# A change to a kernel

A Trainium2 kernel in Tile. Each change is traced through the code before it is run; then its result is given, and at the end why.

## The inputs

From the reference program:

~~~python
D_MODEL = 1024
BATCH = 1
SEQ = 512
DEPTH = 2
HEAD_DIM = 64
N_Q_HEADS = 8
N_KV_HEADS = 2
GQA_GROUP = N_Q_HEADS // N_KV_HEADS
WINDOW = 128
ROPE_THETA = 10000.0
RET_HEADS = 4
RET_QK_DIM = 128
RET_V_DIM = 2 * RET_QK_DIM
RET_CHUNK = 128
RET_THETA = 10000.0
D_FF = 4 * D_MODEL
EPS = 1e-6
ATT_Q = N_Q_HEADS * HEAD_DIM
ATT_KV = N_KV_HEADS * HEAD_DIM
RET_QK = RET_HEADS * RET_QK_DIM
RET_V = RET_HEADS * RET_V_DIM
SPLIT_SIZES = (ATT_Q, ATT_KV, ATT_KV, RET_QK, RET_QK, RET_V, RET_V, D_MODEL, D_MODEL)
W_IN = sum(SPLIT_SIZES)
SPLIT_POINTS = tuple(int(v) for v in np.cumsum(SPLIT_SIZES)[:-1])
kernel_name = "hybrid_swa_sink_retention_gated"
_drawn_inputs = setup_inputs
def setup_inputs(seed: int = 0) -> dict:
    key = jax.random.key(seed)
    ks = jax.random.split(key, 12)
    f32 = jnp.float32
    def nrm(k, shape, fan_in):
        return jax.random.normal(k, shape, f32) * (fan_in ** -0.5)
    return {
        "x": jax.random.normal(ks[0], (BATCH, SEQ, D_MODEL), f32),
        "g_mix": 1.0 + 0.05 * jax.random.normal(ks[1], (DEPTH, D_MODEL), f32),
        "w_in": nrm(ks[2], (DEPTH, D_MODEL, W_IN), D_MODEL),
        "sinks": 0.5 * jax.random.normal(ks[3], (DEPTH, N_Q_HEADS), f32),
        "w_a": nrm(ks[4], (DEPTH, ATT_Q, D_MODEL), ATT_Q),
        "w_b": nrm(ks[5], (DEPTH, RET_V, D_MODEL), RET_V),
        "w_out": nrm(ks[6], (DEPTH, D_MODEL, D_MODEL), D_MODEL),
        "g_mlp": 1.0 + 0.05 * jax.random.normal(ks[7], (DEPTH, D_MODEL), f32),
        "w_up": nrm(ks[8], (DEPTH, D_MODEL, D_FF), D_MODEL),
        "w_down": nrm(ks[9], (DEPTH, D_FF, D_MODEL), D_FF),
        "g_final": 1.0 + 0.05 * jax.random.normal(ks[10], (D_MODEL,), f32),
    }
def setup_inputs(seed=0):
    import zlib
    import numpy as np
    out = dict(_drawn_inputs(seed))
    spreads = {}
    factors = {'sinks': 7.584}
    for name, (base, spread) in spreads.items():
        noise = np.random.default_rng([zlib.crc32(name.encode()), seed]).standard_normal(out[name].shape)
        drawn = base * np.exp(spread * noise) if base else spread * noise
        out[name] = __import__('jax').numpy.asarray(drawn.astype(out[name].dtype))
    for name, factor in factors.items():
        out[name] = (out[name] * factor).astype(out[name].dtype)
    return out
~~~

## The kernel

This version passes the check below. Parts that the changes do not touch are left out, as marked.

~~~python
from contextlib import ExitStack
from functools import partial
import numpy as np
import concourse.bass as bass
import concourse.tile as tile
from concourse import mybir
from concourse._compat import with_exitstack
from concourse.masks import make_identity
F32 = mybir.dt.float32
F32R = mybir.dt.float32r
AF = mybir.ActivationFunctionType
ALU = mybir.AluOpType
AX = mybir.AxisListType
PSUM = bass.MemoryType.PSUM
P = 128
T = 512
D = 1024
KD = D // P
DEPTH = 2
NB = T // P
HEAD_DIM = 64
N_Q = 8
N_KV = 2
RET_HEADS = 4
RET_QK = 128
RET_V = 256
D_FF = 4096
EPS = 1e-6
MASKED = -3.0e38
O_Q = 0
O_K = O_Q + N_Q * HEAD_DIM
O_V = O_K + N_KV * HEAD_DIM
O_RQ = O_V + N_KV * HEAD_DIM
O_RK = O_RQ + RET_HEADS * RET_QK
O_RV = O_RK + RET_HEADS * RET_QK
O_RG = O_RV + RET_HEADS * RET_V
O_GA = O_RG + RET_HEADS * RET_V
O_GB = O_GA + D
N_IN = 46
UNIT = 1024
WARM = 10
PACE = 0.8
DEEP = 3
DELAY = 2
ASIDE = 48
FIRST_WIDE, LAST_WIDE = 6, 32
BETWEEN = (0, 2, 4, 5)
PARKED = ((("w_b", 0), ("w_b", 2), ("w_out", 6), ("w_up", 4), ("w_up", 6), ), (("w_b", 0), ("w_b", 2), ("w_out", 6), ("w_up", 4), ("w_up", 6), ))
PAIR_US, PLAIN_US = 2.45, 5.45
THREE = ()
BY_DMA = (
# ... lines 52 to 58 left out
H = T // 2
CROSSED = (0, 1, 4, 5, 2, 3, 6, 7)
def paired_rows(layer):
    return 6 if layer in THREE else 4
def unit_order(layer):
    def plain(name, *at):
        return [(name, i) for i in range(*at)]
    def pairs(src, *firsts):
        return [("pair", j, part, src) for j in firsts for part in range(4)]
# ... lines 68 to 82 left out
def mlp_sequence():
    seq = [("first", 0, 0), ("pair", 0, 2), ("pair", 0, 3)]
    for q in range(3):
        for i in range(4):
            seq += [("down", q, i), ("pair", q + 1, i)]
    return seq + [("last", 3, 0)]
def wide(chunk):
    return FIRST_WIDE <= chunk < LAST_WIDE
class Slots:
    def __init__(self, tiles):
        self.free = [[(t, i) for i in range(4)] for t in tiles]
    def one(self):
        part = [f for f in self.free if 0 < len(f) < 4]
        f = min(part, key=len) if part else next(f for f in self.free if f)
        return f.pop(0)
    def four(self):
        i = next(i for i, f in enumerate(self.free) if len(f) == 4)
        got, self.free[i] = self.free[i], []
        return got[0][0], got
    def give(self, *slots):
        for s in slots:
            own = [f for f in self.free if f and f[0][0] is s[0]]
            if own:
                own[0].append(s)
            else:
                next(f for f in self.free if not f).append(s)
def view(slot):
    return slot[0][:, slot[1], :]
@with_exitstack
def decoder(ctx, tc, xT, x_first, w_in, w_a, w_b, w_out, w_up, w_down, tables, decay, band, triangles, g_last, out):
    nc = tc.nc
    weights = {"w_in": w_in, "w_a": w_a, "w_b": w_b, "w_out": w_out, "w_up": w_up, "w_down": w_down}
    const = ctx.enter_context(tc.tile_pool(name="const", bufs=1))
    wpool = ctx.enter_context(tc.tile_pool(name="wpool", bufs=3))
    tmp = ctx.enter_context(tc.tile_pool(name="tmp", bufs=6))
    small = ctx.enter_context(tc.tile_pool(name="small", bufs=6))
    dram = ctx.enter_context(tc.tile_pool(name="dram", bufs=1, space=bass.MemoryType.DRAM))
    ps_mm = ctx.enter_context(tc.tile_pool(name="ps_mm", bufs=5, space=PSUM))
    ps_aux = ctx.enter_context(tc.tile_pool(name="ps_aux", bufs=3, space=PSUM))
    def f32(ap):
        return ap.bitcast(F32)
    def temp(name="t"):
        return tmp.tile([P, T], F32, tag="t", name=name)
    def big(name, dtype=F32):
        return tmp.tile([P, 2, T], dtype, tag="big", name=name, bufs=7)
    def bank(pool, name):
        return pool.tile([P, T], F32, tag=pool.name, name=name)
    n_gain, n_sink = 2 * DEPTH * KD, DEPTH * N_Q
    little_x = const.tile([P, P + KD * T], F32, name="x")
# ... lines 132 to 136 left out
    slots = Slots([const.tile([P, 4, T], F32R, name=f"r{i}") for i in range(14)])
    spill, aside = (dram.tile([P, KD, T], F32, name=n) for n in ("spill", "aside"))
    order = [(layer, *u) for layer in range(DEPTH) for u in unit_order(layer)]
    raws, parts, homes = {}, {}, []
    state = {"next": 0, "loaded": 0, "split": 0}
    def halves(i):
        return (slice(0, UNIT // 2), slice(UNIT // 2, UNIT)) if i < 3 else (slice(0, UNIT),)
    last_low = []
    def raw_tile():
        return wpool.tile([P, UNIT], F32, tag="raw", name="raw")
    x_next = [1]
    def load_x():
        k = x_next[0]
        x_next[0] += 1
        nc.sync.dma_start(x[:, k, :], xT[:, k, :])
    def load_until(n):
        while state["loaded"] < min(n, len(order)):
# ... lines 154 to 157 left out
            else:
                raws[i] = raw_tile()
                for at in halves(i):
                    queue = nc.scalar if i == 0 and at.start == 0 else nc.sync
                    load = queue.dma_start(raws[i][:, at], weights[name][layer, j][:, at]).ins
                    if queue is nc.sync:
# ... lines 164 to 166 left out
            state["loaded"] += 1
            if by_dma and by_dma[0][0] <= starts[i]:
                with tc.issue_after(last_load[0]):
                    add_up(*by_dma.pop(0)[1:])
    LEFT, RIGHT = slice(0, UNIT // 2), slice(UNIT // 2, UNIT)
    made = [(layer, *at) for layer, own in enumerate(PARKED) for at in own] + [(layer, *at) for _, layer, at in BY_DMA]
    park = {at: dram.tile([P, 4, T], F32, name="sums_%d_%s_%d" % at) for at in made}
    def is_parked(i):
        return order[i][1] == "pair" and (order[i][0], order[i][4], order[i][2]) in park
    starts, last_load = [0.0], []
    for u in order:
        starts.append(starts[-1] + (PAIR_US if u[1] == "pair" else PLAIN_US))
    by_dma = list(BY_DMA)
    def add_up(layer, at):
        src, j = at
        one, two = (weights[src][layer, j + a] for a in range(2))
        s = [park[layer, src, j][:, n, :] for n in range(4)]
        nc.sync.dma_start(s[0], two[:, RIGHT])
        nc.sync.dma_start(s[2], two[:, RIGHT])
        nc.gpsimd.dma_start(s[0], two[:, LEFT], accum_op=ALU.add)
        nc.gpsimd.dma_start(s[2], one[:, LEFT], accum_op=ALU.add)
        nc.gpsimd.dma_start(s[1], s[0])
        nc.gpsimd.dma_start(s[1], one[:, LEFT], accum_op=ALU.add)
        nc.gpsimd.dma_start(s[3], s[1])
        nc.gpsimd.dma_start(s[3], one[:, RIGHT], accum_op=ALU.add)
    def load_part(i):
        layer, _, j, part, src = order[i]
        one, two = (weights[src][layer, j + a] for a in range(2))
        if is_parked(i):
            sums = park[layer, src, j]
            raws[i] = raw_tile()
            sides = ((one[:, LEFT], sums[:, 0, :]), (sums[:, 1, :], one[:, RIGHT]), (sums[:, 2, :], sums[:, 3, :]), (two[:, LEFT],))
            for side, part_of in zip((LEFT, RIGHT), sides[part]):
                last_load[:] = [nc.sync.dma_start(raws[i][:, side], part_of).ins]
            return
# ... lines 202 to 206 left out
        elif part == 1:
            raws[i] = big("raw2").rearrange("p a t -> p (a t)")
            nc.sync.dma_start(raws[i][:, RIGHT], one[:, RIGHT])
    def raws_ahead(layer, src, j):
        two = [big("ahead").rearrange("p a t -> p (a t)") for _ in range(2)]
        for b, w in enumerate(two):
            nc.sync.dma_start(w, weights[src][layer, j + b])
        return two
    def sums_ahead(at, two):
        w1, w2 = two
        s1 = temp("ahead1")
        nc.vector.tensor_tensor(s1, w2[:, RIGHT], w2[:, LEFT], ALU.add)
        nc.vector.tensor_tensor(w2[:, RIGHT], w1[:, LEFT], w2[:, RIGHT], ALU.add)
        nc.vector.tensor_tensor(w1[:, LEFT], s1, w1[:, LEFT], ALU.add)
        nc.vector.tensor_tensor(w1[:, RIGHT], w1[:, RIGHT], w1[:, LEFT], ALU.add)
        for n, part in enumerate((s1, w1[:, LEFT], w2[:, RIGHT], w1[:, RIGHT])):
            nc.sync.dma_start(park[at][:, n, :], part)
    def add_part(i):
# ... lines 225 to 231 left out
        elif part == 2:
            raws[i] = big("raw3").rearrange("p a t -> p (a t)")
            w1, w2, z2 = raws[i - 2], raws[i + 1], raws[i - 1]
            nc.vector.tensor_tensor(raws[i][:, LEFT], w1[:, LEFT], w2[:, RIGHT], ALU.add)
            nc.vector.tensor_tensor(raws[i][:, RIGHT], z2[:, RIGHT], z2[:, LEFT], ALU.add)
    def split_until(n):
        while state["split"] < min(n, len(order)):
            i = state["split"]
            load_until(i + 3)
            paired = order[i][1] == "pair"
            if paired and not is_parked(i):
                add_part(i)
            raw = raws[i]
            if homes and i >= len(order) - len(homes):
                home = homes[len(order) - 1 - i]
                hi, lo = (home[:, 2 * a : 2 * a + 2, :].rearrange("p a t -> p (a t)") for a in range(2))
            else:
                first = (ASIDE, ASIDE) if paired else (0, 0)
                if paired and order[i][4] == "w_up" and wide(order[i][2]):
                    first = (ASIDE, 0)
                hi, lo = (
                    wpool.tile([P, UNIT + P], F32R, tag=n, name=n)[:, a : a + UNIT] for n, a in zip(("hi", "lo"), first)
                )
            for at in (LEFT,) if paired and order[i][3] == 3 else halves(i):
                if i == 0 and at.start == 0:
                    nc.vector.tensor_copy(hi[:, at], raw[:, at])
                else:
                    nc.scalar.activation(hi[:, at], raw[:, at], AF.Copy)
                last_low[:] = [nc.vector.tensor_tensor(lo[:, at], raw[:, at], f32(hi[:, at]), ALU.subtract).ins]
            raws.pop(i - 3 if paired and not is_parked(i) else i, None)
            parts[i] = (hi, lo)
            state["split"] += 1
    def unit(name, layer):
        i = state["next"]
        assert order[i][:2] == (layer, name), (order[i], layer, name)
        state["next"] += 1
        split_until(i + 3)
        return parts.pop(i)
# ... lines 270 to 272 left out
    ones = const.tile([P, P], F32R, name="ones")
# ... lines 274 to 277 left out
    for _ in range(WARM):
        nc.tensor.matmul(warm.rearrange("p (a b) -> p a b", b=P), ones, ones.unsqueeze(1).broadcast_to([P, 4, P]), start=True, stop=True)
    mask = const.tile([P, 2 * P], F32, name="mask")
    nc.sync.dma_start(mask, band)
    nc.sync.dma_start(keep, triangles)
    ident = const.tile([P, P], F32, name="ident")
# ... lines 284 to 289 left out
    def products(ps, pairs, start, stop, resume=False):
        n = len(pairs)
        for i, ((ah, al), (bh, bl)) in enumerate(pairs):
            more = {"skip_group_check": True} if resume else {}
            nc.tensor.matmul(ps, ah, bh, start=start and i == 0, stop=False, **more)
            nc.tensor.matmul(ps, ah, bl, start=False, stop=False, **more)
            nc.tensor.matmul(ps, al, bh, start=False, stop=stop and i == n - 1, **more)
    def split(hi, lo, src, scale=None):
        if scale is None:
            nc.scalar.activation(hi, src, AF.Copy)
            nc.vector.tensor_tensor(lo, src, f32(hi), ALU.subtract)
        else:
            nc.scalar.activation(hi, src, AF.Copy, scale=scale)
            nc.vector.scalar_tensor_tensor(lo, src, scale, f32(hi), ALU.mult, ALU.subtract)
    xs, x_homes = [], []
    def new_input():
        x_homes[:] = [slots.four() for _ in range(KD // 2)]
        xs[:] = [(x_homes[k // 2][0][:, k % 2, :], x_homes[k // 2][0][:, 2 + k % 2, :]) for k in range(KD)]
    def old_input():
        for t in x_homes:
            slots.give(*t[1])
    background = []
    credit = [0.0]
    def advance(rate=1.0):
        credit[0] += rate
        while credit[0] >= 1.0:
            credit[0] -= 1.0
            while background:
                try:
                    next(background[0])
                    break
                except StopIteration:
                    background.pop(0)
    def drain():
        while background:
            advance()
    def chunk(name, layer, moving, evacuate, rate=1.0):
        hi, lo = unit(name, layer)
        n = len(moving)
        ps = bank(ps_mm, "mm")
        pairs = [((hi[:, k * P : (k + 1) * P], lo[:, k * P : (k + 1) * P]), moving[k]) for k in range(n)]
        advance(rate)
        products(ps, pairs[: n // 2], True, False)
        advance(rate)
        products(ps, pairs[n // 2 :], False, True)
        evacuate(ps)
    def group(name, layer, moving, evacuates, meanwhile=None):
        banks = [bank(ps_mm, "mm") for _ in range(4)]
        for u in range(4):
            hi, lo = unit(name, layer)
            for j in range(2):
                k = 2 * u + j
                for c, ps in enumerate(banks):
                    cols = slice(j * T + c * P, j * T + (c + 1) * P)
                    products(ps, [((hi[:, cols], lo[:, cols]), moving[k])], k == 0, k == KD - 1)
            if meanwhile and u in meanwhile:
                meanwhile[u]()
        return [partial(evacuate, ps) for ps, evacuate in zip(banks, evacuates)]
    def all_of(steps):
        for step in steps:
            step()
    def two_chunks(name, layer, moving, evacuates):
        banks = [bank(ps_mm, "mm") for _ in range(2)]
        for u in range(2):
            hi, lo = unit(name, layer)
            for j in range(4):
                k = 4 * u + j
                for c, ps in enumerate(banks):
                    cols = slice((2 * j + c) * P, (2 * j + c + 1) * P)
                    products(ps, [((hi[:, cols], lo[:, cols]), moving[k])], k == 0, k == KD - 1)
        for ps, evacuate in zip(banks, evacuates):
            evacuate(ps)
    def square_sum(acc, src, first):
        if first:
            nc.scalar.activation(acc, src, AF.Square)
        else:
            sq = temp("sq")
            nc.scalar.activation(sq, src, AF.Square)
            nc.vector.tensor_tensor(acc, acc, sq, ALU.add)
    def sum_parts(acc, folded=True):
        sh = tmp.tile([P, T], F32R, tag="sh", name="sh", bufs=1)
        if folded:
            upper, lower = slice(0, P // 2), slice(P // 2, P)
            rest = temp("rest")[upper, :]
            nc.scalar.activation(rest, acc[lower, :], AF.Copy)
            nc.vector.tensor_tensor(rest, rest, acc[upper, :], ALU.add)
            split(sh[upper, :], sh[lower, :], rest)
            return [sh]
        sl = tmp.tile([P, T], F32R, tag="sl", name="sl", bufs=1)
        split(sh, sl, acc)
        return [sh, sl]
    def inverse_rms_apart(both, n, dest):
        ps = bank(ps_aux, "ssq")
        for i, part in enumerate(both):
            nc.tensor.matmul(ps, ones, part, start=i == 0, stop=i == len(both) - 1)
        own = temp("own")[:, :P]
        for b in range(NB):
            rows, cols = slice(32 * b, 32 * b + 32), slice(b * P, (b + 1) * P)
            nc.scalar.activation(own[rows, :], ps[rows, cols], AF.Sqrt, bias=eps[rows, :], scale=1.0 / n)
        nc.vector.reciprocal(own, own)
        row = dram.tile([NB, P], F32, tag="row", name="row", bufs=2)
        nc.sync.dma_start(row, own[0 : P : P // NB, :])
        nc.sync.dma_start(dest, row.rearrange("b t -> (b t)").unsqueeze(0).broadcast_to([P, T]))
    def inverse_rms_halved(both, n, dest):
        ps = bank(ps_aux, "ssq")
        for i, part in enumerate(both):
            nc.tensor.matmul(ps, ones, part, start=i == 0, stop=i == len(both) - 1)
        own = temp("own")[:, : T // 2]
        sides = [(slice(a * P // 2, (a + 1) * P // 2), slice(a * T // 2, (a + 1) * T // 2)) for a in range(2)]
        for rows, cols in sides:
            nc.scalar.activation(own[rows, :], ps[rows, cols], AF.Sqrt, bias=eps[rows, :], scale=1.0 / n)
        nc.vector.reciprocal(own, own)
        for rows, cols in sides:
            for there, _ in sides:
                nc.scalar.activation(dest[there, cols], own[rows, :], AF.Copy)
    def inverse_rms(both, n, dest):
        ps = bank(ps_aux, "ssq")
        for i, part in enumerate(both):
            nc.tensor.matmul(ps, ones, part, start=i == 0, stop=i == len(both) - 1)
        nc.scalar.activation(dest, ps, AF.Sqrt, bias=eps, scale=1.0 / n)
        nc.vector.reciprocal(dest, dest)
    acc_of = {}
    def scaled_input(k, which):
        split(*xs[k], x[:, k, :], gain[:, which * KD + k : which * KD + k + 1])
    def squared_input(k, which):
        if k == 0:
            acc_of[which] = tmp.tile([P, T], F32, tag="acc", name="acc", bufs=1)
        square_sum(acc_of[which], x[:, k, :], k == 0)
    class Rms:
        def __init__(self, which, folded):
            self.which, self.folded = which, folded
        def prepare(self):
            self.parts = sum_parts(acc_of.pop(self.which), self.folded)
        def finish(self):
            self.value = tmp.tile([P, T], F32, tag="rstd", name="rstd", bufs=2)
            (inverse_rms if self.folded else inverse_rms_halved)(self.parts, D, self.value)
    def end(layer, uT):
        homes.extend(slots.four()[0] for _ in range(4))
        gains = [temp("gains") for _ in range(2)]
        for f in range(2):
            nc.sync.dma_start(gains[f], g_last[:, f * T : (f + 1) * T])
        two = [big("x0") for _ in range(2)]
        x0 = [two[b // 2][:, b % 2, :] for b in range(NB)]
        sums = [small.tile([P, 8], F32, tag="st", name="st") for _ in range(NB)]
        def turned(f, b, at=slice(0, T)):
            pt = bank(ps_aux, "xT")[:, : at.stop - at.start]
            for i, c in enumerate(range(at.start // P, at.stop // P)):
                nc.tensor.transpose(pt[:, i * P : (i + 1) * P], x[:, 4 * f + c, b * P : (b + 1) * P], ident)
            return pt
        def multiply(ps, k, b, weights, start, stop, resume=False, at=slice(0, T)):
            hi, lo = weights
            cols, rows = slice((k % 2) * T + at.start, (k % 2) * T + at.stop), slice(b * P, (b + 1) * P)
            products(ps, [(tuple(m[:, rows] for m in uT[k]), (hi[:, cols], lo[:, cols]))], start, stop, resume)
# ... lines 443 to 445 left out
        for u in range(4):
            weights = unit("w_down", layer)
            split_until(state["next"] + 2 + u)
            for j in range(2):
                k = 2 * u + j
                for b, ps in enumerate(banks):
                    multiply(ps, k, b, weights, k == 0, k == KD - 1)
        H = T // 2
        steps = [(b, at) for b in range(NB) for at in ((slice(0, T),) if b < NB - 1 else (slice(0, H), slice(H, T)))]
        def seeded(b, at):
            ps = bank(ps_mm, "mm")[:, : at.stop - at.start]
            nc.scalar.activation(ps, turned(1, b, at), AF.Copy)
            return ps
# ... lines 459 to 466 left out
        for i, (b, at) in enumerate(steps):
# ... lines 468 to 490 left out
    def layer_body(layer):
        g_mix, g_mlp = 2 * layer, 2 * layer + 1
        rms_mix, rms_mlp = Rms(g_mix, True), Rms(g_mlp, False)
        def rstd():
            return rms_mix.value
        def forms_home():
            t = slots.four()
            form = t[0].rearrange("p a (b t) -> p (a b) t", t=H).rearrange("p (j k s) t -> p j k s t", k=2, s=2)
            return t, form
        def sum_input(by_form, b, ks):
            (b11, b12), (b21, b22) = ((t[:, :, :H], t[:, :, H:]) for t in b)
            f = [big("sums").rearrange("p a (b t) -> p (a b) t", t=H) for _ in range(2)]
            t1, t2, t3, t4 = f[0][:, 0:2, :], f[0][:, 2:4, :], f[1][:, 0:2, :], f[1][:, 2:4, :]
            def parts_of_forms(j):
                t = by_form[2 * (j // 2) + ks // 2]
                return [t[:, :, :, s, :] for s in range(2)]
            nc.vector.tensor_tensor(t1, b12, b11, ALU.subtract)
            nc.vector.tensor_tensor(t2, b22, t1, ALU.subtract)
            split(*parts_of_forms(0), f[0].rearrange("p (j k) t -> p j k t", k=2), -1.0)
            nc.vector.tensor_tensor(t3, b22, b12, ALU.subtract)
            nc.vector.tensor_tensor(t4, t2, b21, ALU.subtract)
            split(*parts_of_forms(2), f[1].rearrange("p (j k) t -> p j k t", k=2))
        def scaled_pair(ks, which):
            b = [big("xg") for _ in range(2)]
            for part, g in ((0, ks), (1, ks + 4)):
                for i in range(2):
                    col = which * KD + g + i
                    nc.scalar.activation(b[part][:, i, :], x[:, g + i, :], AF.Copy, scale=gain[:, col : col + 1])
            return b
        def form_of(by_form):
            return lambda j: [by_form[2 * (j // 2) + k // 2][:, j % 2, k % 2, :, :] for k in range(4)]
        def block(half, tokens):
            at = slice(tokens * H, tokens * H + H)
            return [x_homes[k // 2][0][:, k % 2 :: 2, at] for k in range(4 * half, 4 * half + 4)]
        FIRST, SECOND = slice(0, H), slice(H, T)
        def narrow_pair(pool, step, form, block, put):
            def multiply(ps, weights, left, moving, start=True):
                hi, lo = weights
                cols = [slice((0 if left else 4 * P) + k * P, (0 if left else 4 * P) + (k + 1) * P) for k in range(4)]
                pairs = [((hi[:, c], lo[:, c]), m if isinstance(m, tuple) else (m[:, 0, :], m[:, 1, :])) for c, m in zip(cols, moving)]
                products(ps, pairs, start, True, not start)
            b, a, e = (bank(pool, "mm")[:, :H] for _ in range(3))
            eu, z = temp("eu"), big("z")
            part = unit("pair", layer)
            multiply(a, part, True, block(0, 0))
# ... lines 536 to 558 left out
        def scaled_tables(i):
            raw, t = big("rawtab"), big("tab")
            nc.sync.dma_start(raw, tables[:, 2 * i : 2 * i + 2, :])
            nc.vector.tensor_tensor(t, raw, rstd().unsqueeze(1).broadcast_to([P, 2, T]), ALU.mult)
            return [t[:, j, :] for j in range(2)]
        def rotate(ps, tabs, early=False):
            a, b = temp("rot"), temp("rot2")
            nc.scalar.activation(b[0:64, :], ps[64:128, :], AF.Copy)
            nc.scalar.activation(b[64:128, :], ps[0:64, :], AF.Copy)
            if early:
                nc.scalar.activation(a, ps, AF.Copy)
            nc.vector.tensor_tensor(a, a if early else ps, tabs[0], ALU.mult)
            nc.vector.tensor_tensor(b, b, tabs[1], ALU.mult)
            nc.vector.tensor_tensor(a, a, b, ALU.add)
            return a
# ... lines 574 to 581 left out
        rcol = small.tile([P, NB], F32, tag="rcol", name="rcol", bufs=2)
        def stats():
            rms_mix.finish()
            attn_tabs.extend(scaled_tables(0))
        def squares():
            for k in range(KD):
                squared_input(k, g_mix)
        def stats_first():
            rms_mix.prepare()
            stats()
        def rstd_columns():
            for b in range(NB):
                own = temp("sm")[:, :P]
                nc.vector.tensor_tensor_reduce(
                    own, rstd()[:, b * P : (b + 1) * P], ident, 1.0, 0.0, ALU.mult, ALU.add, rcol[:, b : b + 1]
                )
        def beside(g, stack, src):
            for s in range(2):
                own, other = 64 * s + 32 * g, 64 * s + 32 - 32 * g
                nc.sync.dma_start(f32(stack)[other : other + 32, :], f32(src)[own : own + 32, :])
        def put_k(ps):
            r = rotate(ps, attn_tabs, layer == 0)
            lo = big("klo")[:, 0, :]
            for g in range(N_KV):
                nc.scalar.activation(kh[g], r, AF.Copy)
            nc.vector.tensor_tensor(lo, r, f32(kh[0]), ALU.subtract)
            for g in range(N_KV):
                nc.vector.tensor_scalar(kl[g], lo, half[:, g : g + 1], None, ALU.mult)
                beside(g, kh[g], kh[g])
        def put_v(ps):
            r = big("v")[:, 0, :]
            if layer == 0:
                nc.scalar.activation(r, ps, AF.Copy)
            nc.vector.tensor_tensor(r, r if layer == 0 else ps, rstd(), ALU.mult)
            v_box.append(r)
        def turn_v():
            r = v_box.pop()
            pt = bank(ps_aux, "vT")
            for b in range(NB):
                nc.tensor.transpose(pt[:, b * P : (b + 1) * P], r[:, b * P : (b + 1) * P], ident)
            for g in range(N_KV):
                own, other = slice(64 * g, 64 * g + 64), slice(64 - 64 * g, 128 - 64 * g)
                src = pt.rearrange("p (b e) -> p b e", e=P)[:, :, own]
                both = v_both[g].rearrange("p (b e) -> p b e", e=P)
                high = v_high[g].rearrange("p (b e) -> p b e", e=P)
                split(both[:, :, own], both[:, :, other], src)
                nc.scalar.activation(high[:, :, own], src, AF.Copy)
        qlo = []
        def put_q(c):
            def put(ps):
                r = rotate(ps, attn_tabs, layer == 0 and c < 2)
                if c % 2 == 0:
                    qlo[:] = [big("qlo")]
                lo = qlo[0][:, c % 2, :]
                for g in range(N_KV):
                    nc.scalar.activation(q_s[g][:, c, :], r, AF.Copy)
                nc.vector.tensor_tensor(lo, r, f32(q_s[0][:, c, :]), ALU.subtract)
                for g in range(N_KV):
                    beside(g, q_s[g][:, c, :], lo)
            return put
# ... lines 642 to 653 left out
        def attention():
# ... lines 655 to 676 left out
            def weighted(n):
                at = slice(n * P, (n + 1) * P)
                both = big("whole")
                rest, whole = both[:, 0, :], both[:, 1, :]
                for g in range(N_KV):
                    own, other = slice(64 * g, 64 * g + 64), slice(64 - 64 * g, 128 - 64 * g)
# ... lines 683 to 690 left out
                    nc.scalar.activation(rest[own, :], po[other, :], AF.Copy)
                    nc.vector.tensor_tensor(whole[own, :], po[own, :], rest[own, :], ALU.add)
                split(a_h[:, :, at], a_l[:, :, at], whole.rearrange("p (c q) -> p c q", q=P))
            for n in range(NB):
                w = P if n == 0 else 2 * P
                keys = slice(0, P) if n == 0 else slice((n - 1) * P, (n + 1) * P)
                at = slice(n * P, (n + 1) * P)
                for c in range(4):
# ... lines 699 to 709 left out
                    if c % 2 == 0:
                        two = big("sm")
                    sm = two[:, c % 2, :]
                    if n == 0:
# ... lines 714 to 718 left out
                    st = small.tile([P, 8], F32, tag="st", name="st")
# ... lines 720 to 742 left out
                    nc.vector.tensor_tensor(s3[:, :, :P], s3[:, :, :P], factors, ALU.mult)
                    if ready and c == 1 + DELAY:
                        weighted(ready.pop())
                    if c % 2 == 1:
                        pend.append((n, c - 1, two))
                    if c % 2 == 1 and len(pend) > 1:
                        done = pend.pop(0)
                        transposed(*done)
                        if done[1] == 2:
                            ready.append(done[0])
                    yield
            while pend:
# ... lines 755 to 760 left out
        last_exp = []
        background.append(attention())
        def gate(dest):
            def put(ps):
                nc.vector.tensor_tensor(dest, ps, rstd(), ALU.mult)
                nc.scalar.activation(dest, dest, AF.Sigmoid)
            return put
        mixed = [x[:, c, :] for c in range(KD)]
        def put_gate(c):
            def put(ps):
                nc.vector.tensor_tensor(mixed[c], ps, rstd(), ALU.mult)
            return put
# ... lines 773 to 776 left out
        def put_ret(box, h):
            def put(ps):
                if not ret_tabs:
                    ret_tabs.extend(scaled_tables(1))
                hi, lo = slots.one(), slots.one()
                split(view(hi), view(lo), rotate(ps, ret_tabs))
                box[h] = (hi, lo)
            return put
        def qk(h, rate=1.0, between=lambda: None):
            chunk("w_in", layer, xs, put_ret(rk, h), rate)
            between()
            chunk("w_in", layer, xs, put_ret(rq, h), rate)
# ... lines 789 to 809 left out
        def put_rg(i):
            def put(ps):
                if i % 2 == 0:
                    two = rg_tiles[i // 2] = big("z")
                    rg[i], rg_next[i + 1] = two[:, 0, :], two[:, 1, :]
                else:
                    rg[i] = rg_next.pop(i)
                nc.vector.tensor_tensor(rg[i], ps, rstd(), ALU.mult)
                if i >= 4:
                    silu(i)
            return put
        def silu(i):
            nc.scalar.activation(rg[i], rg[i], AF.Silu)
        ret = {}
        def at(both, part, j):
            if j == NB - 1:
                return view(both[0][2])[:, T // 2 + part * P : T // 2 + (part + 1) * P]
            return view(both[part][j])[:, : T - j * P]
        class Head:
            def __init__(self, h):
                self.h = h
            def scores(self, js):
                h = self.h
                if js[0] == 0:
                    self.dm = tmp.tile([P, T], F32, tag="acc", name="dm", bufs=1)
# ... lines 835 to 837 left out
                for j in js:
# ... lines 839 to 842 left out
                    (tile_h, at_h), (tile_l, at_l) = rq[h]
                    if j == NB - 1 and tile_h is tile_l and at_l > at_h:
                        both = tile_h[:, at_h : at_l + 1 : at_l - at_h, j * P :]
                        nc.tensor.matmul(ps[:, : 2 * P], kh_[:, rows], both, start=True, stop=True)
# ... lines 847 to 860 left out
            def outputs(self, e):
# ... lines 862 to 873 left out
                if e == 0:
                    self.both = big("rr")
                r = self.both[:, e, :]
                nc.scalar.activation(r, ps, AF.Copy)
# ... lines 878 to 880 left out
                nc.scalar.activation(q, r, AF.Square)
                self.rr.append(r)
                self.sq.append(q)
                if e == 1:
                    slots.give(*self.s[0], *self.s[1])
# ... lines 886 to 890 left out
            def norm(self):
                self.inv = temp("inv")
                (inverse_rms if self.h == 3 else inverse_rms_apart)(self.parts, RET_V, self.inv)
            def finish(self):
                h = self.h
                for e in range(2):
                    z = rg.pop(2 * h + e)
                    nc.vector.tensor_tensor(z, z, self.inv, ALU.mult)
                    nc.vector.tensor_tensor(z, self.rr[e], z, ALU.mult)
                    hi, lo = slots.one(), slots.one()
                    split(view(hi), view(lo), z)
                    ret[2 * h + e] = (hi, lo)
        def retention(pair):
# ... lines 904 to 929 left out
            for i in (pair, pair + 2):
                homes_r[i] = forms_home()
                by_form_r[i] = homes_r[i][1]
            sum_input(by_form_r, [rg_tiles[2 * pair], rg_tiles[2 * pair + 1]], 2 * pair)
        homes_r, by_form_r = [None] * 4, [None] * 4
        qk(0, PACE)
# ... lines 936 to 938 left out
        def load_ahead():
            if to_load:
                to_sum.append((to_load[0], raws_ahead(*to_load.pop(0))))
        load_ahead()
        load_ahead()
# ... lines 944 to 950 left out
        def ahead():
            if to_sum:
                with tc.issue_after(last_low[0]):
                    sums_ahead(*to_sum.pop(0))
            load_ahead()
# ... lines 956 to 958 left out
        for u in range(4):
            hi, lo = unit("w_a", layer)
            for j in range(2):
# ... lines 962 to 964 left out
                for k in range(4):
                    cols = slice(k * 256 + j * P, k * 256 + (j + 1) * P)
                    pairs.append(((hi[:, cols], lo[:, cols]), aT[k]))
                products(ps, pairs, True, True)
                nc.vector.tensor_tensor(mixed[c], mixed[c], ps, ALU.mult)
            if u != 2:
                ahead()
        for t in a_t:
            slots.give(*t[1])
        background.append(retention(0))
        qk(2)
        qk(3)
        values(1)
        drain()
        background.append(retention(1))
        for i in range(4, 8):
            chunk("w_in", layer, xs, put_rg(i), 1.25)
        gates, gate_tiles, fresh = [], [], []
        def put_aside(c):
            def put(ps):
                if c % 2 == 0:
                    fresh[:] = [big("gb")]
                gate(fresh[0][:, c % 2, :])(ps)
                if c % 2:
                    nc.sync.dma_start(aside[:, c - 1 : c + 1, :], fresh[0])
            return put
# ... lines 991 to 994 left out
        def gate_tile():
            c = len(gates)
            two = big("gate")
            nc.sync.dma_start(two, aside[:, c : c + 2, :])
            gate_tiles.append(two)
            gates.extend(two[:, j, :] for j in range(2))
        ms = {}
        def split_mixed(c, m):
            hi, lo = slots.one(), slots.one()
            split(view(hi), view(lo), m)
            ms[CROSSED[c]] = (hi, lo)
        def put_mixed(c):
            def put(ps):
                m = gates[c]
                nc.vector.tensor_tensor(m, ps, m, ALU.mult)
                nc.vector.tensor_tensor(m, m, mixed[CROSSED[c]], ALU.add)
                split_mixed(c, m)
            return put
        rT = [tuple(view(s) for s in ret[k]) for k in range(KD)]
        delayed = []
        def delayed_step():
            turn = iter(range(6))
            def step(ins):
                now = next(turn)
                if now in (2, 4) and delayed:
                    with tc.issue_after(ins):
                        delayed.pop(0)()
            return step
        def mixed_pair(c):
            gate_tile()
            two, own = gate_tiles[c // 2], CROSSED[c]
            def put(i, at, src, z, sign=1.0):
                if sign < 0:
                    return nc.vector.scalar_tensor_tensor(two[:, i, at], src, sign, two[:, i, at], ALU.mult, ALU.mult)
                return nc.vector.tensor_tensor(two[:, i, at], two[:, i, at], src, ALU.mult)
            narrow_pair(ps_aux if c == 0 else ps_mm, delayed_step(), form_of(by_form_r), block_r, put)
            nc.vector.tensor_tensor(two, two, x[:, own : own + 2, :], ALU.add)
            delayed.extend(partial(split_mixed, c + i, gates[c + i]) for i in range(2))
        def block_r(half, tokens):
            at = slice(tokens * H, tokens * H + H)
            return [tuple(m[:, at] for m in rT[CROSSED[k]]) for k in range(4 * half, 4 * half + 4)]
        for c in (0, 2):
            mixed_pair(c)
        homes_m = [forms_home(), None, forms_home(), None]
        by_form_m = [h and h[1] for h in homes_m]
        delayed.append(partial(sum_input, by_form_m, gate_tiles[:2], 0))
        if layer in THREE:
            mixed_pair(4)
        all_of(delayed)
        delayed.clear()
        for t, _ in homes_r:
# ... lines 1046 to 1053 left out
        by_form_m[:] = [h[1] for h in homes_m]
        sum_input(by_form_m, gate_tiles[2:], 2)
        source = xT if layer == 0 else spill
        for c in range(KD):
            nc.sync.dma_start(x[:, c, :], source[:, c, :])
        new_input()
        def next_input(c):
            scaled_input(c, g_mlp)
            squared_input(c, g_mlp)
        def put_x(c):
            def put(ps):
                nc.vector.tensor_tensor(x[:, c, :], x[:, c, :], ps, ALU.add)
                delayed.append(partial(next_input, c))
            return put
        def add_to_x(c):
            def put(i, at, src, z, sign=1.0):
                own = x[:, c + i, at] if isinstance(i, int) else x[:, c : c + 2, at]
                return nc.vector.tensor_tensor(own, own, src, ALU.add if sign > 0 else ALU.subtract)
            return put
        mT = [tuple(view(s) for s in ms[k]) for k in range(KD)]
        def block_m(half, tokens):
            at = slice(tokens * H, tokens * H + H)
            return [tuple(m[:, at] for m in mT[k]) for k in range(4 * half, 4 * half + 4)]
# ... lines 1077 to 1084 left out
        for t, _ in homes_m:
            slots.give(*t[1])
        def positive(i, at, src, z, sign=1.0):
            factor = rms_mlp.value[:, at]
            if not isinstance(i, int):
                factor = factor.unsqueeze(1).broadcast_to([P, 2, H])
            return nc.vector.scalar_tensor_tensor(z[:, i, at], src, 0.0, factor, ALU.max if sign > 0 else ALU.min, ALU.mult)
        homes_x = [forms_home() for _ in range(4)]
        by_form = [h[1] for h in homes_x]
        form = form_of(by_form)
        up = [[] for _ in range(4)]
        up_tiles = [[] for _ in range(4)]
        up_slots = [[] for _ in range(4)]
        def put_up(ps):
            t = temp("up")
            nc.vector.scalar_tensor_tensor(t, ps, 0.0, rms_mlp.value, ALU.max, ALU.mult)
            nc.scalar.activation(t, t, AF.Square)
            hi, lo = slots.one(), slots.one()
            split(view(hi), view(lo), t)
            up[0].append((view(hi), view(lo)))
            up_slots[0].extend((hi, lo))
        def up_home():
            if any(len(f) == 4 for f in slots.free):
                t, own = slots.four()
                return t[:, 0:2, :], t[:, 2:4, :], own
            return big("uhi", F32R), big("ulo", F32R), []
        def wide_pair(first, close, pool, step):
            def multiply(ps, weights, left, moving, start=True):
                hi, lo = weights
                more = {} if start else {"skip_group_check": True}
                both = ps.rearrange("p (s t) -> p s t", t=H)
                for k, m in enumerate(moving):
                    c = slice((0 if left else 4 * P) + k * P, (0 if left else 4 * P) + (k + 1) * P)
                    nc.tensor.matmul(both, hi[:, c], m, start=start and k == 0, stop=False, **more)
                    nc.tensor.matmul(ps[:, :H], lo[:, c], m[:, 0, :], start=False, stop=k == 3 and start, **more)
            def total(dest, ps, other, sign):
                if sign < 0:
                    nc.vector.scalar_tensor_tensor(dest, ps, sign, other, ALU.mult, ALU.subtract)
                else:
                    nc.vector.tensor_tensor(dest, ps, other, ALU.add)
            def join(dest, ps, sign=1.0):
                side = temp("side")[:, :H]
                nc.scalar.activation(side, ps[:, H:], AF.Copy)
                total(dest, ps[:, :H], side, sign)
            def join_copied(dest, ps, u, sign=1.0):
                nc.vector.tensor_tensor(u[:, :H], u[:, :H], u[:, H:], ALU.add)
                nc.vector.tensor_tensor(u[:, :H], u[:, :H], ps[:, H:], ALU.add)
                total(dest, ps[:, :H], u[:, :H], sign)
            b, a, e = (bank(pool, "mm") for _ in range(3))
            eu, bu, z = temp("eu"), temp("bu"), big("z")
            part = unit("pair", layer)
            multiply(a, part, True, block(0, 0))
            if first:
                nc.tensor.matmul(b, part[0][:, :P], xs[0][0], start=True, stop=True)
            ins = nc.vector.tensor_copy(b, a).ins if close else nc.scalar.activation(b, a, AF.Copy).ins
            step(ins)
            multiply(e, part, False, form(0))
            ins = nc.scalar.activation(eu, e, AF.Copy).ins
            step(ins)
            part = unit("pair", layer)
            multiply(b, part, True, form(1), False)
            ins = nc.scalar.activation(bu, b, AF.Copy).ins
            step(ins)
            multiply(a, part, False, block(1, 0), False)
            join(z[:, 0, :H], a)
            step(ins)
            part = unit("pair", layer)
            multiply(b, part, True, form(2), False)
            join_copied(z[:, 1, H:], b, eu, -1.0)
            step(ins)
            multiply(e, part, False, block(1, 1), False)
            join_copied(z[:, 0, H:], e, bu)
            step(ins)
            part = unit("pair", layer)
            multiply(b, part, True, form(3), False)
            for half in (1, 0):
                at = slice(half * H, half * H + H)
                if half == 0:
                    join(z[:, 1, at], b, -1.0)
                factor = rms_mlp.value[:, at].unsqueeze(1).broadcast_to([P, 2, H])
                nc.vector.scalar_tensor_tensor(z[:, :, at], z[:, :, at], 0.0, factor, ALU.max, ALU.mult)
            return z
        def pair(q, i, late):
            c = 8 * q + 2 * i
            pool = ps_aux if i % 2 == 0 else ps_mm
            turn = iter(range(7))
            def step(ins):
                now = next(turn)
                while late and now == BETWEEN[4 - len(late)]:
                    with tc.issue_after(ins), tc.issue_after(last_low[0]):
                        late.pop(0)()
            z = wide_pair(c == FIRST_WIDE + 2, i == 0 and q > 1, pool, step) if wide(c) else narrow_pair(pool, step, form, block, positive)
            all_of(late)
            late.clear()
            hi, lo, own = up_home()
            up_tiles[q].append((hi, lo))
            for i in range(2):
                nc.scalar.activation(z[:, i, :], z[:, i, :], AF.Square)
                split(hi[:, i, :], lo[:, i, :], z[:, i, :])
                up[q].append((hi[:, i, :], lo[:, i, :]))
            up_slots[q].extend(own)
        def put_down(c, last=False):
            def put(ps):
                nc.vector.tensor_tensor(x[:, c, :], x[:, c, :], ps, ALU.add)
                if last:
                    scaled_input(c, g_mix + 2)
                    squared_input(c, g_mix + 2)
                    nc.sync.dma_start(spill[:, c, :], x[:, c, :])
            return put
        def first_hooks():
            def at1():
                rms_mlp.finish()
                sum_input(by_form, scaled_pair(2, g_mlp), 2)
            return {0: lambda: (rms_mlp.prepare(), sum_input(by_form, scaled_pair(0, g_mlp), 0)), 1: at1}
        def last_quarter(q):
            new_input()
            homes_u = [forms_home() for _ in range(4)]
            by_form_u = [h[1] for h in homes_u]
            def block_u(half, tokens):
                at = slice(tokens * H, tokens * H + H)
                return [tuple(m[:, at] for m in up[q][k]) for k in range(4 * half, 4 * half + 4)]
            def sum_up(ks):
                whole = [big("up") for _ in range(2)]
                for z, (hi, lo) in zip(whole, up_tiles[q][ks // 2 :: 2]):
                    nc.vector.tensor_tensor(z, f32(hi), f32(lo), ALU.add)
                sum_input(by_form_u, whole, ks)
            def close(c):
                scaled_input(c, g_mix + 2)
                squared_input(c, g_mix + 2)
                nc.sync.dma_start(spill[:, c, :], x[:, c, :])
            waiting = []
            def spread():
                turn = iter(range(6))
                def step(ins):
                    if next(turn) in (1, 2, 4) and waiting:
                        with tc.issue_after(ins):
                            waiting.pop(0)()
                return step
            evacuates = [put_down(c) for c in range(4)]
            all_of(group("w_down", layer, up[q], evacuates, {0: partial(sum_up, 0), 1: partial(sum_up, 2)}))
            waiting.extend(partial(close, c) for c in range(4))
            for c in (4, 6):
                narrow_pair(ps_aux if c == 4 else ps_mm, spread(), form_of(by_form_u), block_u, add_to_x(c))
                waiting.extend(partial(close, c + i) for i in range(2))
            all_of(waiting)
            slots.give(*up_slots[q])
            for t, _ in homes_u:
                slots.give(*t[1])
        for what, q, i in mlp_sequence():
            if what == "first":
                late = group("w_up", layer, xs, [put_up] * 4, first_hooks())
            elif what == "pair":
                pair(q, i, late)
                if (q, i) == (3, 3):
                    old_input()
                    for t, _ in homes_x:
                        slots.give(*t[1])
            elif what == "down":
                two_chunks("w_down", layer, up[q], [put_down(2 * i), put_down(2 * i + 1)])
                if i == 3:
                    slots.give(*up_slots[q])
            elif layer == DEPTH - 1:
                end(layer, up[q])
            else:
                last_quarter(q)
    new_input()
    scaled_input(0, 0)
    split_until(1)
    for u in (2, 3):
        for k in (2 * u - 3, 2 * u - 2):
            scaled_input(k, 0)
        split_until(u)
    for k in range(5, KD):
        scaled_input(k, 0)
    for layer in range(DEPTH):
        layer_body(layer)
def _by_chunk(w, cols):
    return w[:, cols].reshape(-1, P, len(cols)).transpose(1, 0, 2)
def _units_group(w, cols):
    t = _by_chunk(w, cols)
    return [t[:, 2 * u : 2 * u + 2].reshape(P, UNIT) for u in range(4)]
def _units_twos(w):
    units = []
    for i in range(0, w.shape[1], 2 * P):
        t = _by_chunk(w, np.arange(i, i + 2 * P))
        units += [t[:, 4 * u : 4 * u + 4].reshape(P, UNIT) for u in range(2)]
    return units
def _units_chunks(w, cols):
    n = UNIT // (w.shape[0] // P)
    return [_by_chunk(w, cols[i : i + n]).reshape(P, UNIT) for i in range(0, len(cols), n)]
# ... lines 1275 to 1282 left out
    def pairs(o, h):
        return np.concatenate([o + h * RET_QK + 2 * r(64) + s for s in range(2)])
    def qk(h):
        return _units_chunks(w, pairs(O_RK, h)) + _units_chunks(w, pairs(O_RQ, h))
# ... lines 1287 to 1298 left out
def _crossed(cols):
    return cols.reshape(KD, P)[list(CROSSED)].reshape(-1)
def _swapped(u):
    return np.concatenate([u[:, UNIT // 2 :], u[:, : UNIT // 2]], 1)
def _out_units(w):
    r = np.arange
    units = _units_twos(w[_crossed(r(D))][:, : 2 * P])
    return units + [_swapped(u) if i % 2 else u for i, u in enumerate(_units_chunks(w, 2 * P + r(D - 2 * P)))]
def _ret_units(w, layer):
    cols, n = _crossed(np.arange(D)), paired_rows(layer) * P
    paired = _units_chunks(w[cols], cols[:n])
    return [_swapped(u) if i % 2 else u for i, u in enumerate(paired)] + _units_chunks(w, cols[n:])
def _up_units(w):
    units = _units_group(w, np.arange(T))
    for i, u in enumerate(_units_chunks(w, np.arange(T, D_FF))):
        units.append(np.concatenate([u[:, UNIT // 2 :], u[:, : UNIT // 2]], 1) if i % 2 else u)
    return units
def _down_units(w, last):
    units = []
    for q in range(4):
        rows = w[q * D : (q + 1) * D]
        if q < 3:
            units += _units_twos(rows)
        elif last:
            units += _units_group(rows, np.arange(T)) + _units_group(rows, T + np.arange(T))
        else:
            units += _half_grouped(rows)
    return units
def _half_grouped(w):
    r = np.arange
    paired = _units_chunks(w, T + r(T))
    return _units_group(w, r(T)) + [_swapped(u) if i % 2 else u for i, u in enumerate(paired)]
def _stack(w, of):
    return np.ascontiguousarray(np.stack([np.stack(of(m)) for m in w]))
def _tables():
# ... lines 1334 to 1336 left out
    ang = pos[None, :] * np.tile(inv, 4)[:, None]
    sign = np.where(np.arange(P) < 64, f(-1), f(1))[:, None]
    steps = np.append(np.arange(63, dtype=f) * (f(1) / f(63)), f(1))
    theta = f(1.0) / np.power(10000.0, steps.astype(np.float64)).astype(f)
    ang_r = pos[None, :] * np.tile(theta, 2)[:, None]
# ... lines 1342 to 1348 left out
    before = np.arange(P)[None, :] < np.arange(P)[:, None]
# ... lines 1350 to 1375 left out
def kernel(**inputs):
# ... lines 1377 to 1380 left out
    args = {
        n: nc.dram_tensor(f"{n}_in", a.shape, mybir.dt.from_np(a.dtype), kind="ExternalInput").ap()
        for n, a in arrays.items()
    }
    out = nc.dram_tensor("y_out", (T, D), F32, kind="ExternalOutput").ap()
# ... lines 1386 to 1391 left out
~~~

## The check

Each version is built for the chip and then run in the instruction-level simulator with its race detector on. The run must end, and the outputs must be finite and agree with the reference within bounds. A version can fail by a data race, a semaphore race, a deadlock, NaN or inf, wrong values, a read of memory that it has not written, or a refusal by the build. The simulator fills memory that was never written with NaN and refuses most reads of bytes that still belong to an earlier tile. Tile gives a tile its slot at its first write; tiles of one tag take their slots in the order in which the code first writes them, while other ready work may be reordered; a deadlock over slots is found when the kernel is built.

## Change 1, to the kernel above

~~~diff
--- before.py
+++ after.py
@@ -1177,7 +1177,7 @@
             all_of(late)
             late.clear()
             hi, lo, own = up_home()
-            up_tiles[q].append((hi, lo))
+            up_tiles[q].append(z)
             for i in range(2):
                 nc.scalar.activation(z[:, i, :], z[:, i, :], AF.Square)
                 split(hi[:, i, :], lo[:, i, :], z[:, i, :])
@@ -1204,10 +1204,7 @@
                 at = slice(tokens * H, tokens * H + H)
                 return [tuple(m[:, at] for m in up[q][k]) for k in range(4 * half, 4 * half + 4)]
             def sum_up(ks):
-                whole = [big("up") for _ in range(2)]
-                for z, (hi, lo) in zip(whole, up_tiles[q][ks // 2 :: 2]):
-                    nc.vector.tensor_tensor(z, f32(hi), f32(lo), ALU.add)
-                sum_input(by_form_u, whole, ks)
+                sum_input(by_form_u, up_tiles[q][ks // 2 :: 2], ks)
             def close(c):
                 scaled_input(c, g_mix + 2)
                 squared_input(c, g_mix + 2)
~~~

### Trace

1. Hunks in order.
- Hunk 1, `pair`: `up_tiles[q]` now holds `z`, the tile returned by `wide_pair` or `narrow_pair`, in place of `(hi, lo)`. In `wide_pair` it is `big("z")`: pool `tmp`, tag "big", `bufs=7`, shape [128, 2, 512] fp32.
- Hunk 2, `sum_up`: two `big("up")` tiles and two VectorE adds `hi + lo` are removed. `sum_input` reads `up_tiles[q][ks // 2 :: 2]` directly. No PSUM bank or shape changes.

2. Values. After the append, `pair` runs `activation(z[:, i, :], z[:, i, :], AF.Square)` in place and then `split(hi, lo, z)`. So `z` holds the squared value, and `hi + lo` was that value up to rounding. `sum_input` only reads `b`, through `t[:, :, :H]` and `t[:, :, H:]`, and writes `f`. The operand is an fp32 SBUF tile of the same shape as `whole`, legal for VectorE. The arithmetic is unchanged.

3. Which tiles live longer. `last_quarter(q)` runs only for `("last", 3, 0)` with `layer != DEPTH - 1`, so layer 0, q = 3. For q = 0..2 and in layer 1 nothing reads the list, and those `z` end at their split as before. For q = 3, `sum_up(0)` reads z0 and z2 (`[0::2]`) and `sum_up(2)` reads z1 and z3 (`[1::2]`). Four "big" slots are now held until `last_quarter`.

4. Which pair routine. `c = 8 * 3 + 2 * i` gives 24, 26, 28, 30. `wide` is `6 <= c < 32`, so all four use `wide_pair`, where `z = big("z")` is printed.

5. Sequence for the last stretch: down(2,0), pair(3,0), down(2,1), pair(3,1), down(2,2), pair(3,2), down(2,3), pair(3,3), last. `slots.give(*up_slots[2])` comes after down(2,3), and `old_input()` with the `homes_x` release comes after pair(3,3).

6. Does `up_home` also take "big" tiles? It does when no `slots` tile is wholly free. There are 14 tiles.
- In the MLP, `x_homes` holds 4 and `homes_x` holds 4, so at most 6 remain, if the earlier holders were returned in the lines left out.
- q = 0: four `put_up` take 8 slots (2 tiles), and pairs (0,2) and (0,3) take 2 tiles. 2 remain.
- Pairs (1,0) and (1,1) take those 2. Pair (1,2) finds none and takes `uhi`, `ulo`. down(0,3) returns 4, pair (1,3) takes 1, and 3 are free.
- Pairs (2,0), (2,1) and (2,2) take 3. down(1,3) returns 3, pair (2,3) takes 1, and 2 are free.
- Pairs (3,0) and (3,1) take 2. Pair (3,2) finds none and takes `big("uhi")`, `big("ulo")`. Pair (3,3) comes after 4 are returned.

Six free tiles is an upper bound, so fewer would only add "big" tiles. `uhi` and `ulo` of (3,2) are `up[3][4]` and `up[3][5]`. They are read by the matmuls of `group` at k = 4, 5 (u = 2) and by `block_u` later.

7. Count of "big" at `sum_up(0)`, called through `meanwhile[0]` after u = 0. Live are z0, z1, z2, z3, `uhi` and `ulo`, which makes 6 of 7. `sum_input` allocates `f = [big("sums")... for _ in range(2)]`. f[0] takes slot 7 at `tensor_tensor(t1, b12, b11)`. Then `tensor_tensor(t3, b22, b12)` first writes f[1] and needs an eighth slot.

8. Can any holder be released first?
- z0 is b11 and b12: `t3` itself reads b12, so z0 is held.
- z2 is b21 and b22: read by `t3` and `t4`.
- f[0] holds `t2`, which `t4 = t2 - b21` reads, and `t4` lies in f[1].
- z1 and z3 are read by `sum_up(2)`. Its `t1` first writes another "big" tile, which by tag order comes after f[1].
- `uhi` and `ulo` are read by `block_u(1, ...)` in the `narrow_pair` calls. Those accumulate with `form_of(by_form_u)` products, which need f[1]'s split. The body of `narrow_pair` is partly left out, but its printed `z = big("z")` is also later in the tag.

All seven slots wait on the write of f[1], which is a cycle.

9. Check against the passing code at the same point. Live were `uhi`, `ulo`, two `whole` and two `f`, which makes 6 of 7. removed The new version needs 8. `add_part`, `load_part` and `unit_order` are partly left out and can only add holders.

10. Removed block. The adds carried waits on `hi` and `lo`. `sum_input` now waits on ScalarE's Square writes to `z`, which Tile tracks as read-after-write on that tile. No access loses its order, and every byte of `z` is written in `wide_pair` before it is read.

11. Weighing. Values, operands and ordering close at steps 2 and 10. The one fault is the slot cycle on tag "big": 8 tiles are needed against 7 slots at `t3` of `sum_up(0)` in layer 0. It may come earlier if look-ahead weight tiles compete during pair (3,3). It holds on every schedule and should be found when the kernel is built, so the forecast is a deadlock.

Verdict before the run: it deadlocks (chance of passing: 5 in 100).

### Result

The version deadlocked.

~~~text
DeadlockException: Deadlock detected!
Tile sums_6444 (needed by I-6449, InstTensorTensor from kernel.py::510) is waiting for a slot of tag 'big' of pool 'tmp' (bufs=7); all of that tag's slots are held by sums_6443, uhi_6226, ulo_6227, z_5774, z_5950, z_6126, z_6304.
Tile hi_6605 (needed by I-6607, InstActivation from kernel.py::259) is waiting for a slot of tag 'hi' (without tag= or offset=, a tile's tag is its name) of pool 'wpool' (bufs=3); all of that tag's slots are held by hi_6497, hi_6527, hi_6567.
Tile raw_6641 (needed by I-6642, InstDMACopy from kernel.py::200) is waiting for a slot of tag 'raw' (without tag= or offset=, a tile's tag is its name) of pool 'wpool' (bufs=3); all of that tag's slots are held by raw_6525, raw_6564, raw_6602.
If the tiles on a line above must be live at the same time, raise bufs= for their tag or give some of them another tag.
  line 1383, in kernel: with tile.TileContext(nc, schedule_with_timeline_sim=True) as tc:
~~~

## Trying a fix

Steps 7 and 8 found it: sums_6444, the second `big("sums")`, waits at I-6449 while sums_6443, uhi_6226, ulo_6227 and four z tiles hold tag 'big' (bufs=7). The repair houses both sums in one `slots` tile, free after `homes_u`, leaving `up_tiles` unchanged.

~~~diff
--- before.py
+++ after.py
@@ -498,7 +498,8 @@
             form = t[0].rearrange("p a (b t) -> p (a b) t", t=H).rearrange("p (j k s) t -> p j k s t", k=2, s=2)
             return t, form
-        def sum_input(by_form, b, ks):
+        def sum_input(by_form, b, ks, spare=None):
             (b11, b12), (b21, b22) = ((t[:, :, :H], t[:, :, H:]) for t in b)
-            f = [big("sums").rearrange("p a (b t) -> p (a b) t", t=H) for _ in range(2)]
+            room = [big("sums") for _ in range(2)] if spare is None else [f32(spare[:, a : a + 2, :]) for a in (0, 2)]
+            f = [s.rearrange("p a (b t) -> p (a b) t", t=H) for s in room]
             t1, t2, t3, t4 = f[0][:, 0:2, :], f[0][:, 2:4, :], f[1][:, 0:2, :], f[1][:, 2:4, :]
             def parts_of_forms(j):
@@ -1200,4 +1201,5 @@
             new_input()
             homes_u = [forms_home() for _ in range(4)]
+            spare = slots.four()
             by_form_u = [h[1] for h in homes_u]
             def block_u(half, tokens):
@@ -1205,5 +1207,5 @@
                 return [tuple(m[:, at] for m in up[q][k]) for k in range(4 * half, 4 * half + 4)]
             def sum_up(ks):
-                sum_input(by_form_u, up_tiles[q][ks // 2 :: 2], ks)
+                sum_input(by_form_u, up_tiles[q][ks // 2 :: 2], ks, spare[0])
             def close(c):
                 scaled_input(c, g_mix + 2)
@@ -1228,4 +1230,5 @@
             for t, _ in homes_u:
                 slots.give(*t[1])
+            slots.give(*spare[1])
         for what, q, i in mlp_sequence():
             if what == "first":
~~~

Tag 'big' then holds four z tiles, uhi and ulo, 6 of 7, and no sum needs a slot there. Of 14 slot tiles, up[3] keeps 3, new_input 4 and homes_u 4, so 3 should remain and one is taken; no memory is added. The second sum_up waits for the first one's splits, without a cycle. The remaining risks are fp32 writes through an F32R tile and holders in left-out lines. Chance of passing: 85 in 100.

The patched version was refused by the build.

~~~text
DOES NOT COMPILE: [INTERNAL_ERROR] [NCC_INLA001] Unhandled exception with message: === BIR verification failed ===
Reason: Instruction output is consumed by FP32r matmult I-795 but is not rounded to FP32r
Instruction: I-6443
Opcode: TensorTensor
Instruction Source: (TensorTensor: I-6443)Source Kernel "kernel:"File "kernel.py",line 508
Output index: 0
Argument AP:
Access Pattern: [[2048,128],[1,512]]
Offset: 0
Memory Location: {r7_83}@SB<0,78464>(128x8192)#Internal DebugInfo: <r7_83||[128, 4, 512]>
[cut]
~~~

### A second try, on top of the first

The first try cured the deadlock: the kernel was scheduled and reached verification. Its patch was at fault elsewhere. I-6443, a TensorTensor at line 508, writes `t1` as unrounded fp32 into r7_83, an F32R slot tile that FP32r matmult I-795 also reads; the verifier judges the memory location, so a matmul that reads earlier contents still counts. Rounding the sums would defeat their hi/lo split. The message is cut after its `Memory Location` line. The sums need plain F32 room outside tag 'big'. Each of `t1` to `t4` is [P, 2, H], which is 512 fp32 values, exactly one `temp`. Tag "t" has six slots and needs four per call. Only `sum_up` takes this path, with one `split` per sum; other callers keep `big`, and the spare slot goes.

~~~diff
--- before.py
+++ after.py
@@ -498,18 +498,27 @@
             form = t[0].rearrange("p a (b t) -> p (a b) t", t=H).rearrange("p (j k s) t -> p j k s t", k=2, s=2)
             return t, form
-        def sum_input(by_form, b, ks, spare=None):
+        def sum_input(by_form, b, ks, by_temp=False):
             (b11, b12), (b21, b22) = ((t[:, :, :H], t[:, :, H:]) for t in b)
-            room = [big("sums") for _ in range(2)] if spare is None else [f32(spare[:, a : a + 2, :]) for a in (0, 2)]
-            f = [s.rearrange("p a (b t) -> p (a b) t", t=H) for s in room]
-            t1, t2, t3, t4 = f[0][:, 0:2, :], f[0][:, 2:4, :], f[1][:, 0:2, :], f[1][:, 2:4, :]
+            if by_temp:
+                t1, t2, t3, t4 = [temp("sums").rearrange("p (k t) -> p k t", t=H) for _ in range(4)]
+            else:
+                f = [big("sums").rearrange("p a (b t) -> p (a b) t", t=H) for _ in range(2)]
+                t1, t2, t3, t4 = f[0][:, 0:2, :], f[0][:, 2:4, :], f[1][:, 0:2, :], f[1][:, 2:4, :]
             def parts_of_forms(j):
                 t = by_form[2 * (j // 2) + ks // 2]
                 return [t[:, :, :, s, :] for s in range(2)]
+            def split_forms(j, sums, scale=None):
+                hi, lo = parts_of_forms(j)
+                if by_temp:
+                    for n, src in enumerate(sums):
+                        split(hi[:, n, :, :], lo[:, n, :, :], src, scale)
+                else:
+                    split(hi, lo, f[j // 2].rearrange("p (j k) t -> p j k t", k=2), scale)
             nc.vector.tensor_tensor(t1, b12, b11, ALU.subtract)
             nc.vector.tensor_tensor(t2, b22, t1, ALU.subtract)
-            split(*parts_of_forms(0), f[0].rearrange("p (j k) t -> p j k t", k=2), -1.0)
+            split_forms(0, (t1, t2), -1.0)
             nc.vector.tensor_tensor(t3, b22, b12, ALU.subtract)
             nc.vector.tensor_tensor(t4, t2, b21, ALU.subtract)
-            split(*parts_of_forms(2), f[1].rearrange("p (j k) t -> p j k t", k=2))
+            split_forms(2, (t3, t4))
         def scaled_pair(ks, which):
             b = [big("xg") for _ in range(2)]
@@ -1201,5 +1210,4 @@
             new_input()
             homes_u = [forms_home() for _ in range(4)]
-            spare = slots.four()
             by_form_u = [h[1] for h in homes_u]
             def block_u(half, tokens):
@@ -1207,5 +1215,5 @@
                 return [tuple(m[:, at] for m in up[q][k]) for k in range(4 * half, 4 * half + 4)]
             def sum_up(ks):
-                sum_input(by_form_u, up_tiles[q][ks // 2 :: 2], ks, spare[0])
+                sum_input(by_form_u, up_tiles[q][ks // 2 :: 2], ks, True)
             def close(c):
                 scaled_input(c, g_mix + 2)
@@ -1230,5 +1238,4 @@
             for t, _ in homes_u:
                 slots.give(*t[1])
-            slots.give(*spare[1])
         for what, q, i in mlp_sequence():
             if what == "first":
~~~

No F32R tile receives an unrounded sum any more, and tag 'big' still carries 6 of 7 there. The four sums take 4 of the 6 "t" slots; the earlier temporaries of `wide_pair` end before them, and the second call reuses slots that the first call's splits release. Each `split` covers one j of the same form, so values stay. Left-out holders of "t" and the view of two-dimensional temporaries are the small remaining risks. Chance of passing: 88 in 100.

The patched version passed the check.

The run confirms that the kernel builds and that its outputs agree with the reference in the simulator; the patched version was not run on a chip. It cures the slot cycle: `up_tiles` still holds `z`, the two adds stay removed, and `bufs` is unchanged. It gives up one wide `split` for two narrow ones per pair of sums. That tag "t" had room rested partly on left-out lines; the run bears it out.

## Why change 1 failed

Tiles of one tag that must live together need a slot each. Before the change, each `z` ended at its `split`, and `whole` was rebuilt for two pairs at a time, which kept the count within `bufs`.

The first try met a second rule: the build refuses a TensorTensor output that is not rounded to FP32r in a tile that an FP32r matmul consumes. Unrounded sums therefore need a tile that no such matmul reads, such as a `temp`.

On a chip. The build stops while the instructions are being ordered, so no program exists and nothing reaches a chip.

The trace in hindsight. Steps 7 and 8 decided it, and the cycle that they found holds.

Step 6 assumed that the left-out lines return earlier `slots` holders. One `uhi`, `ulo` pair, numbered between z_6126 and z_6304, fits pair (3,2) and six free tiles. Step 8 leaned on the partly left-out `narrow_pair` for the last readers of `uhi` and `ulo`; the message shows both held. Its clause that the form products need f[1]'s split is true of `form(2)` and `form(3)` only, since `form(0)` and `form(1)` read the splits of f[0]. Those two still wait on f[1] through the tag order, because each form also needs the second `sum_up`, whose first "big" tile comes after f[1]. Step 11's doubt about an earlier stop from look-ahead weight tiles is settled: the waiting tile is sums_6444, and no `raw2` or `raw3` is among the holders.

To carry over. When a change makes a later stage read an earlier tile instead of rebuilding its value, recount the live tiles of that tag against `bufs` at each first write up to the new last read. Include tiles taken on a fallback branch such as the one in `up_home`. When a tile is moved to other room, check that room's dtype and its other readers as well as its size.
